# A change to a kernel

A Trainium2 kernel in Tile. Each change is traced through the code before it is run; then its result is given, and at the end why.

## The inputs

From the reference program:

~~~python
D_MODEL = 1024
BATCH = 1
SEQ = 1024
DEPTH = 1
DEC_BATCH = 8
DEC_SEQ = 4
PAST_LEN = 512
PAGE_SIZE = 128
MIX_WIDTH = D_MODEL
ATTN_WIDTH = MIX_WIDTH // 2
SSM_WIDTH = MIX_WIDTH - ATTN_WIDTH
HEAD_DIM = 64
N_HEADS = ATTN_WIDTH // HEAD_DIM
SSM_GROUP = 16
N_GROUPS = SSM_WIDTH // SSM_GROUP
STATE_DIM = 64
D_FF = 4 * D_MODEL
PLE_DIM = 256
Q_BLOCK = 128
IN_WIDTH = 3 * ATTN_WIDTH + N_HEADS + SSM_WIDTH
ALPHA = (2.0 * DEPTH) ** 0.25
BETA = (8.0 * DEPTH) ** -0.25
LN_EPS = 1e-5
FGATE_BIAS = 3.0
DT_MIN = 1e-3
DT_MAX = 1e-1
NEG_INF = -1e30
kernel_name = "fox_s5_parallel_heads_deepnorm_step"
~~~

The reference program's inputs, by name, type and shape:

~~~text
x_prompt: float32 [1, 1024, 1024]
x_sample: float32 [8, 4, 1024]
cache_k: float32 [1, 40, 128, 8, 64]
cache_v: float32 [1, 40, 128, 8, 64]
cache_logf: float32 [1, 40, 128, 8]
state_re: float32 [1, 8, 32, 64]
state_im: float32 [1, 8, 32, 64]
page_table: int32 [8, 4]
p_prompt: float32 [1, 1, 1024, 256]
p_sample: float32 [1, 8, 4, 256]
ln_in_g: float32 [1024]
ln_in_b: float32 [1024]
w_in: float32 [1, 1024, 2056]
b_f: float32 [1, 8]
lam_re: float32 [1, 32, 64]
lam_im: float32 [1, 32, 64]
log_dt: float32 [1, 32]
b_re: float32 [1, 32, 64, 16]
b_im: float32 [1, 32, 64, 16]
c_re: float32 [1, 32, 16, 64]
c_im: float32 [1, 32, 16, 64]
d_skip: float32 [1, 32, 16]
w_glu: float32 [1, 512, 512]
b_glu: float32 [1, 512]
w_out: float32 [1, 1024, 1024]
ln1_g: float32 [1, 1024]
ln1_b: float32 [1, 1024]
w_up: float32 [1, 1024, 4096]
w_down: float32 [1, 4096, 1024]
w_pe: float32 [1, 256, 1024]
w_pg: float32 [1, 1024, 1024]
b_pg: float32 [1, 1024]
ln2_g: float32 [1, 1024]
ln2_b: float32 [1, 1024]
~~~

## The kernel

This version passes the check below. Parts that the changes do not touch are left out, as marked.

~~~python
from contextlib import ExitStack
import numpy as np
import concourse.bass as bass
import concourse.tile as tile
from concourse import mybir
F32 = mybir.dt.float32
F32R = mybir.dt.float32r
I32 = mybir.dt.int32
U32 = mybir.dt.uint32
AF = mybir.ActivationFunctionType
ALU = mybir.AluOpType
AX = mybir.AxisListType
PSUM = bass.MemoryType.PSUM
DRAM = bass.MemoryType.DRAM
D = 1024
T = 1024
NS = 32
NT = T + NS
KD = D // 128
CH = NT // 3
HN = NT // 2
PC = NT // 4
H = 8
HD = 64
AW = 512
L = 8
NC = T // L
CB = NC + 8
NG = 32
GH = 16
FF = 4096
ALPHA = float(2.0 ** 0.25)
EPS = 1e-5
NEG = -1e30
TWO_PI = 6.283185307179586
MAGIC = 12582912.0
# ... lines 37 to 45 left out
    b4, h, q = r // 32, (r // 4) % 8, r % 4
# ... lines 47 to 60 left out
def fox_s5_step(tc, a, o):
    nc = tc.nc
    V, S, G, PE, SY = nc.vector, nc.scalar, nc.gpsimd, nc.tensor, nc.sync
    ctx = ExitStack()
    def pool(name, bufs=1, stack=ctx, side="left", space=None):
        if space is DRAM:
            return stack.enter_context(tc.tile_pool(name=name, bufs=bufs, space=space))
        kw = {} if space is None else {"space": space}
        return stack.enter_context(tc.tile_pool(name=name, bufs=bufs, side=side, reuse_waits="tile", **kw))
    def tt(e, out, x, y, op):
        e.tensor_tensor(out, x, y, op=op)
    def ts(e, out, x, s1, op0, s2=None, op1=None):
        if op1 is None:
            e.tensor_scalar(out, x, s1, None, op0=op0)
        else:
            e.tensor_scalar(out, x, s1, s2, op0=op0, op1=op1)
    def stt(out, x, s, y, op0, op1):
        V.scalar_tensor_tensor(out=out, in0=x, scalar=s, in1=y, op0=op0, op1=op1)
    def f(x):
        return x.bitcast(F32)
    MUL, ADD, SUB, MAX, MIN = ALU.mult, ALU.add, ALU.subtract, ALU.max, ALU.min
# ... lines 82 to 85 left out
    def psum(name, **bufs):
        if cur:
            cur["ctx"].close()
        cur["ctx"] = ExitStack()
        cur["pool"] = pool(name, stack=cur["ctx"], space=PSUM)
        cur["bufs"] = bufs
    def bank2(name, tag="w"):
        return cur["pool"].tile([128, 2, 512], F32, tag=tag, name=name, bufs=cur["bufs"][tag])
    def bank(name="x", tag="b"):
        return cur["pool"].tile([128, 512], F32, tag=tag, name=name, bufs=cur["bufs"][tag])
    psum("psA", w=2, f=4)
    cst = cp.tile([128, OM], F32, name="cst")
    ident = cst[:, IDENT:IDENT + 128]
    hd = dp.tile([NT, D], F32, name="hd")
    qd = dp.tile([2, AW, NT], F32, name="qd")
    kkd = dp.tile([2, AW, NT], F32, name="kkd")
    vd = dp.tile([NT, AW], F32, name="vd")
    mixd = dp.tile([D, NT], F32, name="mixd")
    ud = dp.tile([4, 128, L * CB], F32, name="ud")
    yd = dp.tile([4, 128, L * CB], F32, name="yd")
    kd = dp.tile([NG, GH, 128], F32, name="kd")
    rld = dp.tile([H, T], F32, name="rld")
    cad = dp.tile([H, 8, T], F32, name="cad")
    pfd = dp.tile([8, H, 512], F32, name="pfd")
    lfd = dp.tile([8, H, 4], F32, name="lfd")
    pcd = dp.tile([64, 512], F32, name="pcd")
    w_in = a["w_in"][0]
    tiles = [(i * 128, 128) for i in range(8)] + [(T, NS)]
    mh = cp.tile([128, 1], F32, name="mh")
    V.memset(mh, -0.5)
    def tok_rows(prompt, sample, t0, r):
        return prompt[t0:t0 + r] if t0 < T else sample
    x_p, x_s = a["x_prompt"][0], a["x_sample"].rearrange("b t d -> (b t) d")
    def col128(vec, n, name, p=cp):
        t = p.tile([128, n], F32, name=name)
        SY.dma_start(out=t, in_=vec.rearrange("(k p) -> p k", p=128))
        return t
    def bcast(vec, name, p):
        t = p.tile([128, D], F32, name=name)
        SY.dma_start(out=t, in_=vec.rearrange("(o d) -> o d", o=1).broadcast_to([128, D]))
        return t
    def split(x, hi, lo, e=V):
        S.copy(hi, x)
        tt(e, lo, x, f(hi), SUB)
    def fold(out, ps, p):
        x = p.tile([NS, 512], F32, tag="fold", name="fold", bufs=1)
        S.copy(x, ps[32:64])
        tt(V, out, x, ps[0:32], ADD)
    def newest(engine):
        return [i for i in nc.cur_bb.bb.instructions if i.engine == engine][-1]
    def load_w(ap, nk=8):
        raw = wp.tile([128, nk, 128], F32, tag="raw", name="raw", bufs=2)
        SY.dma_start(out=raw, in_=ap.rearrange("(k p) c -> p k c", p=128))
        hi = wp.tile([128, nk, 128], F32R, tag="whi", name="whi", bufs=2)
        lo = wp.tile([128, nk, 128], F32R, tag="wlo", name="wlo", bufs=2)
        S.copy(hi, raw)
        tt(V, lo, raw, f(hi), SUB)
        return hi, lo
    def mm3(outs, w, x, nk):
        whi, wlo = w
        xhi, xlo = x
        for out, c0, n in outs:
            for k in range(nk):
                for i, (wt, xt) in enumerate(((whi, xhi), (whi, xlo), (wlo, xhi))):
                    PE.matmul(out, lhsT=wt[:, k], rhs=xt[:, k, c0:c0 + n],
                              start=(k == 0 and i == 0), stop=(k == nk - 1 and i == 2))
    def dense(w, x, nk, n=CH, last=CH):
        p2, p1 = bank2("mm2"), bank("mm1")
        mm3([(p2[:, 0, :n], 0, n), (p2[:, 1, :n], n, n), (p1[:, :last], 2 * n, last)], w, x, nk)
        return p2[:, :, :n], p1[:, :last]
    def ln_norm(p, halves, r):
        st = p.tile([128, 2, 6], F32, tag="lnst", name="st", bufs=3)
        for j, x in enumerate(halves):
            V.bn_stats(out=st[:r, j, :], in_=x)
        mv = p.tile([128, 2], F32, tag="lnmv", name="mv", bufs=3)
        V.bn_aggr(out=mv[:r], in_=st[:r])
        rs = p.tile([128, 1], F32, tag="lnrs", name="rs", bufs=3)
        ts(V, rs[:r], mv[:r, 1:2], EPS, ADD)
        tt(G, rs[:r], rs[:r], mh[:r], ALU.pow)
        nb = p.tile([128, 1], F32, tag="lnnb", name="nb", bufs=3)
        stt(nb[:r], mv[:r, 0:1], -1.0, rs[:r], MUL, MUL)
        return nb, rs
    hctx = ExitStack()
    hp = pool("hT", stack=hctx)
    hhi = hp.tile([128, KD, NT], F32R, name="hhi")
    hlo = hp.tile([128, KD, NT], F32R, name="hlo")
    with ExitStack() as st0:
        lp = pool("ln0", stack=st0, side="right")
        def load_x(i):
            t0, r = tiles[i]
            xt = lp.tile([128, D], F32, tag="x", name="xt", bufs=4)
            SY.dma_start(out=xt[:r], in_=tok_rows(x_p, x_s, t0, r))
            return xt
        hts = []
        def prep(i):
            xt = xts[i] if i < len(xts) else load_x(i)
            r = tiles[i][1]
            nb, rs = ln_norm(lp, [xt[:r, :512], xt[:r, 512:]], r)
            ht = lp.tile([128, D], F32, tag="h", name="ht", bufs=3)
            S.activation(out=ht[:r], in_=xt[:r], func=AF.Identity, scale=rs[:r], bias=nb[:r])
            tt(V, ht[:r], ht[:r], g_b[:r], MUL)
            hr = lp.tile([128, D], F32, tag="hr", name="hr", bufs=4)
            tt(G if i else V, hr[:r], ht[:r], b_b[:r], ADD)
            hts.append(hr)
# ... lines 190 to 193 left out
        zero = lp.tile([128, 512], F32R, name="zero")
# ... lines 195 to 198 left out
        wvh = lp.tile([128, KD, AW], F32R, name="wvh")
        wvl = lp.tile([128, KD, AW], F32R, name="wvl")
        prep(0)
        for k in range(0, KD, 2):
            raw = lp.tile([128, 2, AW], F32, tag="rawv", name="rawv", bufs=4)
# ... lines 204 to 206 left out
        for i, (t0, r) in enumerate(tiles):
# ... lines 208 to 218 left out
            if thin:
                xx = lp.tile([128, KD, 2 * NS], F32R, name="xx")
# ... lines 221 to 234 left out
            vs = lp.tile([128, AW], F32, tag="v", name="vs", bufs=2)
# ... lines 236 to 255 left out
    with ExitStack() as st1:
# ... lines 257 to 259 left out
        def bc(x, shape, *axes):
            for ax in axes:
                x = x.unsqueeze(ax)
            return x.broadcast_to(shape)
        def small(name):
            return sc.tile([128, NG], F32, name=name)
        def flip(name="xps"):
            return bank(name, "f")
        lamt = sc.tile([64, 2, 64], F32, name="lamt")
# ... lines 269 to 273 left out
        lam = sc.tile([128, 2, NG], F32, name="lam")
# ... lines 275 to 278 left out
        def exp_acc(x, name):
            n, r, q = small(name + "n"), small(name + "r"), small(name + "q")
            ni = sc.tile([128, NG], I32, name=name + "i")
# ... lines 282 to 300 left out
        def wrap(x, name):
            n, r = small(name + "n"), small(name + "r")
            ts(V, n, x, 1.0 / TWO_PI, MUL, MAGIC, ADD)
            ts(V, n, n, MAGIC, SUB)
            stt(r, n, -C1, x, MUL, ADD)
            stt(r, n, -C2, r, MUL, ADD)
            stt(r, n, -C3, r, MUL, ADD)
            ts(V, r, r, 3.1415925, MIN, -3.1415925, MAX)
            return r
        hpi = sc.tile([128, 1], F32, name="hpi")
# ... lines 311 to 321 left out
        pr = sc.tile([128, 9, NG], F32, name="pr")
        pi = sc.tile([128, 9, NG], F32, name="pi")
# ... lines 324 to 327 left out
        ta = sc.tile([128, 4, NG], F32, name="ta")
# ... lines 329 to 353 left out
        bbr, bbi = (sc.tile(sh, F32, name=n) for n in ("bbr", "bbi"))
        bri = ep.tile([128, 2, NG, GH], F32, tag="e", name="bri")
        bre, bim = bri[:, 0], bri[:, 1]
        tc1 = ep.tile(sh, F32, tag="kt", name="tc1", bufs=1)
# ... lines 358 to 366 left out
        p1, p2 = (sc.tile([128, 9, NG], F32, name=n) for n in ("p1", "p2"))
        q1, q2 = (sc.tile([128, L, NG], F32, name=n) for n in ("q1", "q2"))
# ... lines 369 to 378 left out
        crr, cii = (sc.tile([128, NG, GH], F32, name=n) for n in ("crr", "cii"))
        for dst, nm in ((crr, "c_re"), (cii, "c_im")):
            ct = ep.tile([128, 4, 2, HD], F32, tag="e", name="ct")
# ... lines 382 to 387 left out
        h0 = sc.tile([128, 8, NG], F32, name="h0")
        h0w = sc.tile([128, 8, NG], F32, name="h0w")
        for dst, order in ((h0, ("state_re", "state_im")), (h0w, ("state_im", "state_re"))):
            t = ep.tile([128, 2, 2, HD], F32, tag="e", name="h0t")
# ... lines 392 to 397 left out
        fs = sc.tile([128, 8, NG], F32, name="fs")
        a4 = sc.tile([128, 2, NG], F32, name="a4")
# ... lines 400 to 406 left out
        hlast = sc.tile([128, NG], F32, name="hlast")
# ... lines 408 to 414 left out
        fr, fh, fl_ = (sc.tile([128, 16], F32, name=n) for n in ("fr", "fh_", "fl_"))
        fhr = sc.tile([128, 16], F32R, name="fhr")
        m8p = sc.tile([128, 16], F32, name="m8p")
# ... lines 418 to 426 left out
        def tables(m):
            tcos = sp.tile(sh, F32, tag="tcos", name="tcos")
            tsin = sp.tile(sh, F32, tag="tsin", name="tsin")
            q = slice(4 * m, 4 * m + 4)
            t1, t2 = (sp.tile(sh, F32, tag=n, name=n) for n in ("ra", "rb"))
            tt(V, t1, bc(fh[:, q], sh, 2), bc(iota, sh, 1), MUL)
            tt(V, t2, bc(fl_[:, q], sh, 2), bc(iota, sh, 1), MUL)
            n = sp.tile(sh, F32, tag="rc", name="rn")
# ... lines 435 to 444 left out
        dsk = sc.tile([128, 8], F32, name="dsk")
# ... lines 446 to 449 left out
        def operators(m):
            gs = slice(8 * m, 8 * m + 8)
            def outer(x, y, n):
                xb = x[:, gs].unsqueeze(2).broadcast_to([128, 8, n, GH])
                yb = y[:, :, gs].rearrange("p j g -> p g j").unsqueeze(3).broadcast_to([128, 8, n, GH])
                return xb, yb
            pt_ = sp.tile([128, 8, 9, GH], F32, tag="pts", name="pts", bufs=2)
            tmp = sp.tile([128, 8, 9, GH], F32, tag="cat", name="cat", bufs=1)
# ... lines 458 to 461 left out
            ab = sp.tile([128, 8, L, GH], F32, tag="ab", name="ab", bufs=1)
            abt = sp.tile([128, 8, L, GH], F32, tag="cat", name="abt", bufs=1)
# ... lines 464 to 466 left out
            q_ = sp.tile([128, 8, 128], F32, tag="qt", name="qt", bufs=2)
# ... lines 468 to 473 left out
            bs = sp.tile([128, 8, 32], F32, tag="bs", name="bs")
# ... lines 475 to 484 left out
            ks = sp.tile([128, 2, 128], F32, tag="ks", name="ks", bufs=1)
# ... lines 486 to 491 left out
            tp = sp.tile([128, 8, 128], F32, tag="toep", name="toep", bufs=2)
# ... lines 493 to 497 left out
        def chunks(w):
            for c in range(3):
                ps = bank("mmc", ptag[0])[:, :CH]
                mm3([(ps, c * CH, CH)], w, (hhi, hlo), KD)
                yield c, ps
        u_t = {}
        def project_u(m):
# ... lines 505 to 509 left out
            us = sp.tile([128, L, CB], F32, tag="us", name="us", bufs=1)
# ... lines 511 to 519 left out
            ut = sp.tile([128, 8, CB], F32, tag="ut", name="ut", bufs=2)
# ... lines 521 to 524 left out
        def mixer(m):
            ut, q_, pt_, tp = u_t.pop(m), qt.pop(m), pts.pop(m), toep.pop(m)
            q4 = slice(4 * m, 4 * m + 4)
            xs = sp.tile([128, 4, 2, CB], F32, tag="xs", name="xs")
# ... lines 529 to 540 left out
            xa, xb, ra, rb = (sp.tile(sh, F32, tag=n, name=n) for n in ("xa", "xb", "ra", "rb"))
# ... lines 542 to 547 left out
            rm = sp.tile(sh, F32, tag="rc", name="rm")
# ... lines 549 to 555 left out
            hs = sp.tile([128, 4, 2, NC + 1], F32, tag="hs", name="hs")
            G.memset(hs[:, :, :, 0:1], 0.0)
            ha, hb = (sp.tile(sh, F32, tag=n, name=n) for n in ("ra", "rb"))
            ra, rb = (sp.tile(sh, F32, tag=n, name=n) for n in ("rc", "rd"))
# ... lines 560 to 571 left out
            yg = sp.tile([128, 8, CB], F32, tag="us", name="yg")
# ... lines 573 to 591 left out
        idx = sc.tile([32, 1], I32, name="idx")
        SY.dma_start(out=idx, in_=pt32)
        pf = ep.tile([32, 128, H], F32, tag="e", name="pf")
        G.indirect_dma_start(out=pf.rearrange("n t h -> n (t h)"), out_offset=None,
                             in_=a["cache_logf"][0].rearrange("n t h -> n (t h)"),
                             in_offset=bass.IndirectOffsetOnAxis(ap=idx.bitcast(U32), axis=0))
        pfh = ep.tile([32, H, 128], F32, tag="e", name="pfh")
# ... lines 599 to 601 left out
        c2 = ep.tile([64, 2, 512], F32, tag="e", name="c2")
        SY.dma_start(out=c2[:, 0], in_=pfd.rearrange("b h t -> (b h) t"))
        G.memset(c2[:, 1], 1.0)
        pc = ep.tile([64, 512], F32, tag="e", name="pc")
        V.tensor_tensor_scan(out=pc, data0=c2[:, 1], data1=c2[:, 0], initial=0.0, op0=MUL, op1=ADD)
# ... lines 607 to 611 left out
        rawf = sp.tile([128, KD, H], F32, tag="ra", name="rawf")
        SY.dma_start(out=rawf, in_=w_in[:, 3 * AW:3 * AW + H].rearrange("(k p) c -> p k c", p=128))
        wf = sp.tile([128, KD, 40], F32R, tag="xs", name="wf")
# ... lines 615 to 617 left out
        bf = sc.tile([8, 1], F32, name="bf")
        SY.dma_start(out=bf, in_=a["b_f"].rearrange("o h -> h o"))
        fx = ep.tile([8, 3, CH], F32, tag="e", name="fx")
# ... lines 621 to 632 left out
        A, B, C, Dd = (sp.tile([128, 72], F32, tag=t, name=n) for n, t in
# ... lines 634 to 649 left out
        lf = ep.tile([8, NT], F32, tag="e", name="lf")
# ... lines 651 to 661 left out
        one = sp.tile([8, T], F32, tag="qt", name="one", bufs=2)
        G.memset(one, 1.0)
        c_ = ep.tile([8, T], F32, tag="e", name="csum")
        V.tensor_tensor_scan(out=c_, data0=one, data1=lf[:, 0:T], initial=0.0, op0=MUL, op1=ADD)
        cx = ep.tile([128, T], F32R, tag="e", name="cx")
# ... lines 667 to 673 left out
        ks_t = cp.tile([128, 4, NS], F32, name="kst")
        qs_t = cp.tile([128, 4, NS], F32, name="qst")
        def project_k(m):
            w = load_w(w_in[:, AW + 128 * m:AW + 128 * (m + 1)])
            ke = ep.tile([128, NT], F32, tag="e", name="ke")
            for c, ps in chunks(w):
                cs_ = slice(c * CH, (c + 1) * CH)
                kh = ep.tile([128, CH], F32R, tag="eh", name="kh")
                kl = ep.tile([128, CH], F32R, tag="el", name="kl")
# ... lines 683 to 689 left out
            for u in range(3):
                p2_ = flip()
                if u < 2:
                    kt = ep.tile([128, 4, 128], F32, tag="kt", name="kt", bufs=1)
# ... lines 694 to 700 left out
                else:
                    kt = ep.tile([NS, 128], F32, tag="kts", name="kts", bufs=1)
                    S.copy(kt, p2_[0:NS, 0:128])
                    SY.dma_start(out=a["o_ks"][:, cs_], in_=kt)
        def project_q(m):
            w = load_w(w_in[:, 128 * m:128 * (m + 1)])
            for c, ps in chunks(w):
                cs_ = slice(c * CH, (c + 1) * CH)
                qh = ep.tile([128, CH], F32R, tag="eh", name="qh")
                ql = ep.tile([128, CH], F32R, tag="el", name="ql")
                S.mul(qh, ps, -0.125)
                stt(ql, ps, -0.125, f(qh), MUL, SUB)
                SY.dma_start(out=qd[0, 128 * m:128 * m + 128, cs_], in_=f(qh))
                SY.dma_start(out=qd[1, 128 * m:128 * m + 128, cs_], in_=f(ql))
            tt(G, qs_t[:, m], f(qh[:, CH - NS:CH]), f(ql[:, CH - NS:CH]), ADD)
        def last_states():
            so = ep.tile([128, 4, 128], F32, tag="kt", name="so", bufs=1)
            ps = flip()
            for u in range(2):
                PE.transpose(ps[:, u * 128:u * 128 + 128], fs[:, 4 * u:4 * u + 4].rearrange("p b g -> p (b g)"), ident)
            PE.transpose(ps[0:NG, 256:384], hlast, ident)
            S.copy(so[:, 0:2].rearrange("p u c -> p (u c)"), ps[:, 0:256])
            S.copy(so[0:NG, 2], ps[0:NG, 256:384])
            for ri, nm in enumerate(("re", "im")):
                cs_ = slice(ri * 64, ri * 64 + 64)
                G.dma_start(out=a["o_s%ss" % nm].rearrange("(u b) g p -> (b g) u p", u=2), in_=so[:, 0:2, cs_])
                G.dma_start(out=a["o_s%sp" % nm], in_=so[0:NG, 2, cs_])
# ... lines 728 to 744 left out
    def slot(j, d=F32R):
        return (h1x, h1b)[j // 2].tile([128, 2 * L * CB], d, tag=f"u{j}", name="u", bufs=1)
    msk = aq_.tile([128, 512], F32, name="msk", bufs=1)
# ... lines 748 to 750 left out
    def loads(h):
        hs_ = slice(h * 64, h * 64 + 64)
        qa = aq_.tile([128, T], F32R, tag="qa", name="qa")
        qb = aq_.tile([68, T], F32R, tag="qb", name="qb")
        ka = aq_.tile([128, T], F32R, tag="ka", name="ka")
        kb = aq_.tile([68, T], F32R, tag="kb", name="kb")
# ... lines 757 to 764 left out
    def vload(h):
        vs_[h] = ap_.tile([128, 8, HD], F32, tag="vr", name="vr")
        SY.dma_start(out=vs_[h], in_=vd[0:T].rearrange("(i p) c -> p i c", p=128)[:, :, h * 64:h * 64 + 64])
    def weights(h):
        qa, qb, ka, kb = ins_.pop(h)
        nm = ap_.tile([128, 8], F32, tag="nm", name="nm")
        for i in range(8):
            W = 128 * (i + 1)
# ... lines 773 to 775 left out
            if nb == 2:
                nm1 = ap_.tile([128, 1], F32, tag="nm1", name="nm1")
# ... lines 778 to 788 left out
            pr_ = ap_.tile([128, 512 * nb], F32, tag=f"row{nb}", name="row", bufs=4)
# ... lines 790 to 794 left out
    def values(h):
        hs_ = slice(h * 64, h * 64 + 64)
        vr = vs_.pop(h)
        vv = ap_.tile([128, 8, 2, HD], F32R, tag="vv", name="vv")
        V.tensor_copy(vv[:, :, 0], vr)
        tt(G, vv[:, :, 1], vr, f(vv[:, :, 0]), SUB)
        for u in range(2):
            po = bank("po", "o")
            for j in range(4 * u + 4):
                i0 = max(j, 4 * u)
                n = 512 * (u + 1) - 128 * i0
                t = bank("tw", "t")[:, 0:n]
                for i in range(i0, 4 * u + 4):
                    PE.transpose(t[:, (i - i0) * 128:(i - i0) * 128 + 128], rows[h, i][:, j * 128:j * 128 + 128], ident)
                ph = ap_.tile([128, 512], F32R, tag="ph", name="ph", bufs=3)[:, 0:n]
                pl = ap_.tile([128, 512], F32R, tag="pl", name="pl", bufs=3)[:, 0:n]
                pe = ap_.tile([128, 512], F32, tag="pe", name="pe", bufs=4)[:, 0:n]
                S.copy(pe, t)
                V.tensor_copy(ph, pe)
                tt(G, pl, pe, f(ph), SUB)
                o = po[:, 512 - n:512]
                v = vv[:, j].rearrange("p a d -> p (a d)")
                PE.matmul(o, lhsT=v, rhs=ph, start=(j == 0), stop=False, skip_group_check=True)
                PE.matmul(o, lhsT=v, rhs=pl, start=False, stop=(j == 4 * u + 3), skip_group_check=True)
                yield
            ol = ap_.tile([64, 512], F32, tag="ol", name="ol", bufs=1)
            S.copy(ol, po[64:128])
            oh = ap_.tile([64, 512], F32, tag="oh", name="oh", bufs=2)
            tt(V, oh, po[0:64], ol, ADD)
            SY.dma_start(out=mixd[hs_, u * 512:u * 512 + 512], in_=oh)
    bg, bgt = [], [0.0, 0.0]
    def fill(t):
        bgt[1] += t
        while bg and bgt[0] < bgt[1]:
            x = next(bg[0], None)
            if x is None:
                bg.pop(0)
            else:
                bgt[0] += x
    def sample(bp):
        def page():
            t = bp.tile([128, AW], F32, tag="pg", name="pg", bufs=6)
            i, z = todo.pop(0)
            if z == "cache_k":
                pvs[i] = SY.value_load(idr[0:1, i:i + 1], min_val=0, max_val=a["cache_k"].shape[1] - 1)
            pv = pvs[i] if z == "cache_k" else pvs.pop(i)
            SY.dma_start(out=t, in_=a[z][0][bass.DynSlice(pv, 1)].rearrange("n t h d -> (n t) (h d)"))
            pages.append(t)
# ... lines 843 to 847 left out
        idr = bp.tile([1, 32], I32, name="idr", bufs=1)
# ... lines 849 to 853 left out
        l4 = bp.tile([64, 2, 4], F32, name="l4", bufs=1)
        SY.dma_start(out=l4[:, 0], in_=lfd.rearrange("b h t -> (b h) t"))
        G.memset(l4[:, 1], 1.0)
        V.tensor_tensor_scan(out=cc[:, 512:516], data0=l4[:, 1], data1=l4[:, 0], initial=0.0, op0=MUL, op1=ADD)
# ... lines 858 to 863 left out
        oT = bp.tile([128, 4, NS], F32, name="oT", bufs=1)
        pages, pvs = [], {}
        todo = [(16 * half + b4 * 4 + g, z) for half in range(2) for z in ("cache_k", "cache_v")
                for g in range(4) for b4 in range(4)]
        for _ in range(6 - 1):
            page()
        yield 0.0
        for half in range(2):
            sel = cst[0:64, SEL + half * 128:SEL + half * 128 + 128]
            ps = bank("ssm", "f")
            PE.matmul(ps, lhsT=sel, rhs=nc_[:, 0:512], start=True, stop=False, skip_group_check=True)
            for g in range(4):
                kT = slot(2 + g % 2, F32)[:, 0:2048].rearrange("p (a b c) -> p a b c", a=4, b=4)
                for b4 in range(4):
                    kp = pages.pop(0)
                    if todo:
                        page()
                    t = bank("tk", "f").rearrange("p (k c) -> p k c", k=4)
                    for hp_ in range(4):
                        PE.transpose(t[:, hp_], kp[:, hp_ * 128:hp_ * 128 + 128], ident)
                    if b4 % 2:
                        V.tensor_copy(kT[:, b4], t)
                    else:
                        S.copy(kT[:, b4], t)
                    yield 0.45
                for hp_ in range(4):
                    for b4 in range(4):
                        PE.matmul(ps[b4 * 32:b4 * 32 + 32, g * 128:g * 128 + 128], lhsT=qbd[:, half * 4 + b4, hp_],
                                  rhs=kT[:, b4, hp_], start=False, stop=(g == 3 and hp_ == 3),
                                  tile_position=(0, b4 * 32), skip_group_check=True)
                yield 0.95
            pn = bank("ssn", "f")[:, 0:8]
            PE.matmul(pn[:, 4:8], lhsT=sel, rhs=cc[:, 512:516], start=True, stop=False, skip_group_check=True)
            PE.matmul(pn[:, 0:4], lhsT=sel, rhs=nc_[:, 512:516], start=False, stop=False, skip_group_check=True)
            for b4 in range(4):
                rows = slice(b4 * 32, b4 * 32 + 32)
                b = half * 4 + b4
                for hp_ in range(4):
                    last = hp_ == 3 and b4 == 3
                    PE.matmul(pn[rows, 0:4], lhsT=qbd[:, b, hp_], rhs=ks_t[:, hp_, 4 * b:4 * b + 4], start=False,
                              stop=last, tile_position=(0, b4 * 32), skip_group_check=True)
            yield 0.9
            cq = bp.tile([128, 4], F32, tag="cq", name="cq")
            tt(V, cq, pn[:, 4:8], cst[:, QM:QM + 4], MUL)
            cq1 = bp.tile([128, 1], F32, tag="cq1", name="cq1")
# ... lines 909 to 911 left out
            nm = bp.tile([128, 1], F32, tag="nm", name="nm")
            V.tensor_reduce(out=nm, in_=p, axis=AX.X, op=MAX, negate=True)
            ll = bp.tile([128, 1], F32, tag="ll", name="ll")
            S.activation(out=p, in_=p, func=AF.Exp, bias=nm, accum_out=ll)
            V.reciprocal(ll, ll)
            ts(V, p, p, ll, MUL)
            yield 0.0
            t = bank("tpp", "f")
            for g in range(4):
                PE.transpose(t[:, g * 128:g * 128 + 128], p[:, g * 128:g * 128 + 128], ident)
            S.copy(pT.rearrange("p g c -> p (g c)"), t)
            pe = bp.tile([128, 8, 4], F32, tag="pe", name="pe")
# ... lines 924 to 927 left out
            pnT = bp.tile([32, 128], F32, tag="pnT", name="pnT")
            S.copy(pnT, t[0:32, 0:128])
            yield 0.6
            po = bank("po", "f")
            for g in range(5):
                vps = [pages.pop(0) for b4 in range(4)] if g < 4 else [vsm] * 4
                for b4 in range(4):
                    rows = slice(b4 * 32, b4 * 32 + 32)
                    PE.matmul(po[rows], lhsT=pT[:, g, rows] if g < 4 else pnT[:, rows], rhs=vps[b4],
                              start=(g == 0), stop=(g == 4), tile_position=(0, b4 * 32), skip_group_check=True)
                for _ in range(4):
                    if todo:
                        page()
                yield 0.95
            om = bp.tile([128, AW], F32, tag="om", name="om", bufs=1)
            tt(V, om, po, om_c, MUL)
            t = bank("tpo", "f")
            for hp_ in range(4):
                PE.matmul(t[:, hp_ * 16:hp_ * 16 + 16], lhsT=om[:, hp_ * 128:hp_ * 128 + 128],
                          rhs=cst[:, OS:OS + 16], start=(hp_ == 0), stop=(hp_ == 3), skip_group_check=True)
            yield 0.3
            S.copy(oT[:, :, half * 16:half * 16 + 16], t[:, 0:64].rearrange("p (k c) -> p k c", k=4))
        SY.dma_start(out=mixd[0:AW, T:NT].rearrange("(k p) c -> p k c", p=128), in_=oT)
    NB = L * CB
    ys = []
    for n in range(2):
        gp.tile([128, NB], F32, tag="sg", name="sg", bufs=2)
    gp.tile([128, NT], F32, tag="mo", name="mo")
    def load_y(m):
        t = gp.tile([128, NB], F32, tag="yf", name="yf", bufs=4)
        if m < 3:
            SY.dma_start(out=t, in_=yd[m])
        else:
            for g in range(8):
                SY.dma_start(out=t[g * 16:g * 16 + 16].rearrange("p (l c) -> p l c", l=L),
                             in_=yd[m].rearrange("(l h) (g c) -> g h l c", l=L, g=8)[g])
        ys.append(t)
    def glu():
        def load_g(m):
            raw, hi, lo = (wp.tile([128, 4, 256], d, tag=t, name=t, bufs=2)
                           for t, d in (("raw", F32), ("whi", F32R), ("wlo", F32R)))
            SY.dma_start(out=raw, in_=a["w_glu"][0][:, 256 * m:256 * m + 256].rearrange("(k p) c -> p k c", p=128))
            split(raw, hi, lo, V)
            return hi, lo
        w = [load_g(0), load_g(1)]
        yield 0.0
        y = []
        for m in range(4):
            if m % 2 == 0:
                sl = [slot(m + j).rearrange("p (m n) -> p m n", m=2) for j in range(2)]
            y.append([x[:, m % 2] for x in sl])
            split(ys[m], *y[m])
            yield 0.0
        for m in range(4):
            hi, lo = (x[:, :, m % 2 * 128:m % 2 * 128 + 128] for x in w[m // 2])
            sg = gp.tile([128, NB], F32, tag="sg", name="sg", bufs=2)
# ... lines 984 to 991 left out
            for (c0, n), ps in zip(cuts, pgs):
                if m:
                    ps = bank("mmg", "f")
                    for k in range(4):
                        for i, (wt, xt) in enumerate(((hi, 0), (hi, 1), (lo, 0))):
                            PE.matmul(ps[:, :n], lhsT=wt[:, k], rhs=y[k][xt][:, c0:c0 + n], start=(k == 0 and i == 0), stop=(k == 3 and i == 2))
                S.activation(out=sg[:, c0:c0 + n], in_=ps[:, :n], func=AF.Tanh, scale=0.5, bias=bglu[:, m:m + 1])
                yield 1.85 if m else 0.0
            ts(V, sg, sg, 0.5, MUL, 0.5, ADD)
            mo = gp.tile([128, NT], F32, tag="mo", name="mo")
            yv = yf.rearrange("p (l c) -> p c l", l=L)
            sv = sg.rearrange("p (l c) -> p c l", l=L)
            tt(V, mo[:, 0:T].rearrange("p (c l) -> p c l", l=L), yv[:, 0:NC], sv[:, 0:NC], MUL)
            tt(V, mo[:, T:NT].rearrange("p (b t) -> p b t", t=4), yv[:, NC:CB, 4:8], sv[:, NC:CB, 4:8], MUL)
            SY.dma_start(out=mixd[AW + 128 * m:AW + 128 * m + 128], in_=mo)
        gctx.close()
    ahead = (x for h in range(H) for x in weights(h))
    def steps(n):
        for _ in range(n):
            next(ahead, None)
# ... lines 1012 to 1019 left out
    lsum = ap_.tile([128, H, 12], F32, name="lsum", bufs=1)
    fill(1e-3)
    vload(0)
    for i in range(4):
        steps(1)
        fill(5)
        if i == 1:
            loads(1)
    for h in range(H - 1):
        for j, _ in enumerate(values(h)):
            if j < 4 or j % 2:
                steps(1)
            fill(.08 if h < 4 else .3)
            if j == 2:
                vload(h + 1)
            if j == 3 and h + 2 < H:
                loads(h + 2)
    vals = values(H - 1)
    for j in range(4):
        next(vals)
        steps(1)
        fill(.3)
# ... lines 1042 to 1047 left out
    def load_wo(k, p, q, e=V):
        hi, lo = (p.tile([128, D], F32R, name=f"wo{n}{k}") for n in "hl")
        raw = q.tile([128, D], F32, tag="raw" if q is wp else "z", name="rawo", bufs=2 if q is wp else 3)
        SY.dma_start(out=raw, in_=a["w_out"][0][k * 128:(k + 1) * 128])
        split(raw, hi, lo, e)
        wo[k] = hi, lo
    for k in range(4, 8):
# ... lines 1055 to 1058 left out
    def load_mx(i):
        mx = wp.tile([128, KD, 128], F32, tag="raw", name="mx", bufs=2)
        t0, r = tiles[i]
        SY.dma_start(out=mx[:, 4:8, :r], in_=mixv[:, 4:8, t0:t0 + r])
        return mx, [wp.tile([128, KD, 128], F32R, tag=t, name=t, bufs=2) for t in ("whi", "wlo")]
    def half(i, k0):
# ... lines 1065 to 1071 left out
        lo = mh_[:, ks_, r:2 * r] if t0 == T else ml_[:, ks_, :r]
        tt(V, lo, mx[:, ks_, :r], f(mh_[:, ks_, :r]), SUB)
        for k in range(k0, k0 + 4):
            for c, ps in enumerate(pss[i]):
                cs_ = slice(c * 512, (c + 1) * 512)
                for j, (x, w) in enumerate(((mh_, wo[k][0]), (mh_, wo[k][1]), (ml_, wo[k][0]))):
                    if t0 == T:
                        if j < 2:
                            n = 2 * r - r * j
                            PE.matmul(ps[:n], lhsT=x[:, k, :n], rhs=w[:, cs_], start=(k == 4 and j == 0), stop=(k == 3),
                                      skip_group_check=True)
                        continue
# ... lines 1084 to 1086 left out
    def load_rb(i, rb=None):
        t0, r = tiles[i]
        if t0 < T:
            rb = wop.tile([128, 4, 128], F32, tag="rb", name="rb", bufs=2) if rb is None else rb
            rbs[i] = rb
            for j in range(2):
                SY.dma_start(out=rb[j * 64:j * 64 + 64, :, :r],
                             in_=rld.rearrange("(k j) t -> j k t", j=2)[j:j + 1, :, t0:t0 + r].broadcast_to([64, 4, r]))
    def load_at(i):
        t0, r = tiles[i]
        mx = mxs[i][0]
        SY.dma_start(out=mx[:, 0:4, :r], in_=mixv[:, 0:4, t0:t0 + r])
        if t0 < T:
            rb = rbs.pop(i)
            tt(V, mx[:, 0:4, :r], mx[:, 0:4, :r], rb[:, :, :r], MUL)
    rl = ap_.tile([128, H, 8], F32, name="rl", bufs=1)
# ... lines 1103 to 1106 left out
    rlt = ap_.tile([64, 128], F32, name="rlt", bufs=1)
    S.copy(rlt, t)
    SY.dma_start(out=rld.rearrange("h (i c) -> (h i) c", c=128), in_=rlt)
    for i in range(2):
        load_rb(i, ap_.tile([128, 512], F32, tag="row1", name="rb", bufs=4).rearrange("p (k n) -> p k n", k=4))
# ... lines 1112 to 1127 left out
    ub = {(kh, 0): [h1p.tile([128, 4, HN], F32R, name=f"u{n}{kh}") for n in "hl"] for kh in range(2)}
    pend = []
    def gate(w, th, tag):
        pss = []
        for c in range(2):
            ps = bank("mmg", tag)[:, 0:PC]
            for k in range(KD):
                xh, xl = (x[:, k % 4, c * PC:(c + 1) * PC] for x in ub[k // 4, th])
                for n, (wt, xt) in enumerate(((w[0], xh), (w[0], xl), (w[1], xh))):
                    PE.matmul(ps, lhsT=wt[:, k], rhs=xt, start=(k == 0 and n == 0), stop=(k == KD - 1 and n == 2))
            pss.append(ps)
        return pss
    def finish():
        z, t0, r = pend.pop(0)
        u_ = op.tile([128, KD, 128], F32, tag="u", name="u", bufs=1)
# ... lines 1143 to 1160 left out
    for n, i in enumerate(order):
        t0, r = tiles[i]
        ht = op.tile([128, D], F32, tag="ht", name="ht")
# ... lines 1164 to 1176 left out
        z = op.tile([128, D], F32, tag="z", name="z", bufs=3)
# ... lines 1178 to 1195 left out
    accd = [dp.tile([128, NT], F32, name=f"accd{i}") for i in range(KD)]
    gd = [dp.tile([128, 7 if i < FF // 512 - 1 else 4, 2, HN], F32, name=f"gd{i}") for i in range(FF // 512)]
    tctx = ExitStack()
    tp_ = pool("comb", stack=tctx, side="right")
    tb = {j: [tp_.tile([128, 4, HN], F32R, name=f"t{n}{j}") for n in "hl"] for j in (3, 0, 1, 2)}
    with ExitStack() as st1:
        pp = pool("gate", stack=st1)
        def load_we(m):
            raw, hi, lo = (pp.tile([128, 2, 128], d, tag=n, name=n, bufs=2) for n, d in (("wer", F32), ("weh", F32R), ("wel", F32R)))
            SY.dma_start(out=raw, in_=a["w_pe"][0][:, 128 * m:128 * m + 128].rearrange("(k p) c -> p k c", p=128))
            split(raw, hi, lo)
            return hi, lo
        pet = [pp.tile([128, 2, NT], F32R, name=f"pet{n}") for n in "hl"]
        def embed():
            praw = [wp.tile([128, 4, 256], F32, tag="raw", name="praw", bufs=2) for j in range(2)]
            ps_ = pp.tile([NS, 256], F32, name="ps_")
# ... lines 1212 to 1222 left out
        for m in range(8):
            w = load_w(a["w_pg"][0][:, 128 * m:128 * m + 128]) if m > 1 else wg[m]
            if m < 4:
                x, y = [pp.tile([128, 2, HN], F32, tag=f"x{j}", name="x") for j in range(2)]
            sg = pp.tile([128, NT], F32, tag="sg", name="sgp", bufs=2)
# ... lines 1228 to 1238 left out
            h1 = pp.tile([128, 2, HN], F32, tag="h1", name="h1t", bufs=1)
# ... lines 1240 to 1258 left out
    def sums(p, x11, x12, x21, x22, n):
        s1, s2, s3, s4 = (p.tile([128, 4 if p is up_ else n, 128], F32, tag=f"s{j}", name="s")[:, 0:n] for j in range(4))
        tt(G, s1, x21, x22, ADD)
        tt(G, s2, s1, x11, SUB)
        tt(G, s3, x11, x21, SUB)
        tt(G, s4, x12, s2, SUB)
        return s1, s2, s3, s4
    def ring(p, x, n, bufs, e=V):
        x_ = p.tile([128, 2, 4 if p is up_ else n, 128], F32R, tag="a", name="a", bufs=bufs)[:, :, 0:n]
        split(x, x_[:, 0], x_[:, 1], e)
        return x_[:, 0], x_[:, 1]
    def wraw():
        return (wp.tile([128, 8, 128], d, tag=t, name=t, bufs=2)
                for t, d in (("raw", F32), ("whi", F32R), ("wlo", F32R)))
    def product(ps, w, x, n, start):
        for k in range(n):
            for j, (wt, xt) in enumerate(((w[0], x[0]), (w[0], x[1]), (w[1], x[0]))):
                for p in range(2):
                    PE.matmul(ps[:, p, :PC], lhsT=wt[:, k], rhs=xt[:, k, p * PC:(p + 1) * PC],
                              start=(start and k == 0 and j == 0), stop=(k == n - 1 and j == 2), skip_group_check=True)
    psum("psU", a=1, c=1, b=2)
    xs_ = (ub[0, 0], tb[1], ub[1, 0], tb[0], tb[2], ub[1, 1], tb[3])
    NP_ = FF // 256
    NG_ = NP_ // 2
    P1, P6, P7, P5, P2, P3, P4, P8 = range(8)
    pacc, gn = {}, [0]
    dnctx = ExitStack()
    def xslot():
        n = (6, 7, 0, 1, 8, 9, 2, 3, 10, 11, 4, 5)[gn[0] % 12]
        gn[0] += 1
        return dn.tile([128, 2, 2, HN], F32R, tag=f"x{n}", name="x")
    def put(gr, c):
        xx = xslot()
        SY.dma_start(out=f(xx[:, 1]), in_=gd[gr][:, c])
        yield
        S.copy(xx[:, 0], f(xx[:, 1]))
        tt(V, xx[:, 1], f(xx[:, 1]), f(xx[:, 0]), SUB)
        yield xx[:, 0], xx[:, 1]
    PO = (P1, P2, P3, P5, P7, P6, P4)
    def q(x, fh, dh):
        return x.rearrange("p (f k h) c -> p f k h c", f=2, k=2)[:, fh, :, dh]
    def dload(gr, m, w=None):
        raw, hi, lo = w or wraw()
        for j, z in enumerate((2 * gr, 2 * gr + NP_)):
            for dh in range(2):
                d0 = (4 * dh + m) * 128
                SY.dma_start(out=q(raw, j, dh),
                             in_=a["w_down"][0][z * 128:z * 128 + 256, d0:d0 + 128].rearrange("(k p) c -> p k c", p=128))
        return raw, hi, lo
    def accload(m):
        for u in range(2):
            SY.dma_start(out=pacc[m][:, P2 + 2 * u:P4 + 2 * u], in_=accd[m + 4 * u].rearrange("p (a n) -> p a n", a=2))
    def dsums(p, w, bufs, ss=None):
        raw, hi, lo = w
        if ss is None:
            ss = sums(p, q(raw, 0, 0), q(raw, 1, 0), q(raw, 0, 1), q(raw, 1, 1), 2)
        s4, s1, s3, s2 = (ring(p, ss[j], 2, bufs, G) for j in (3, 0, 2, 1))
        x11, x12, x22 = ((q(hi, fh, dh), q(lo, fh, dh)) for fh, dh in ((0, 0), (1, 0), (1, 1)))
        return (P1, x11), (P2, x12), (P3, s4), (P5, s1), (P7, s3), (P6, s2), (P4, x22)
    with ExitStack() as st1:
        up_ = pool("up", stack=st1)
        up_.tile([128, 4, HN], F32, tag="e4", name="e4")
        for _ in range(2):
            up_.tile([128, KD, 128], F32, tag="raw", name="raw1", bufs=2)
        for n in ("p1", "p5", "u2", "v"):
            up_.tile([128, HN], F32, tag=n, name=n)
        for j in range(4):
            up_.tile([128, 4, 128], F32, tag=f"s{j}", name="s")
        for _ in range(5):
            up_.tile([128, 2, 4, 128], F32R, tag="a", name="a", bufs=5)
        for i in range(NP_):
            r0, hi, lo = wraw()
            p1, p5, u2, v = (up_.tile([128, HN], F32, tag=n, name=n) for n in ("p1", "p5", "u2", "v"))
            c4, e4 = (up_.tile([128, 4, HN], F32, tag=n, name=n) for n in ("c4", "e4"))
            r1 = up_.tile([128, KD, 128], F32, tag="raw", name="raw1", bufs=2)
# ... lines 1334 to 1344 left out
            def pv_(x):
                return x.rearrange("p (a n) -> p a n", a=2)
# ... lines 1347 to 1396 left out
            pacc[0] = dn.tile([128, 4 * L * CB], F32, name="pacc0")[:, 0:8 * HN].rearrange("p (j n) -> p j n", j=8)
            for n in range(12):
                dn.tile([128, 2, 2, HN], F32R, tag=f"x{n}", name="x")
# ... lines 1400 to 1406 left out
            with tc.manual_schedule(engines={mybir.EngineType.Activation, mybir.EngineType.DVE}):
                for c in "wp4ps5p6ppppab":
                    if c == "p":
                        xs_[PO[len(xs_)]] = next(st.pop(0))
                    elif c == "w":
                        split(*w)
                        ss = sums(up_, *(q(w[0], fh, dh) for fh, dh in ((0, 0), (1, 0), (0, 1), (1, 1))), 2)
                    elif c == "s":
# ... lines 1415 to 1425 left out
    pacc.update({m: pap.tile([128, 8, HN], F32, name=f"pacc{m}") for m in (1, 2, 3)})
    acc = [pacc[m % 4][:, P2 + m // 4 * 2:P4 + m // 4 * 2].rearrange("p a n -> p (a n)") for m in range(KD)]
    def combine(m):
        x = pacc[m]
        for n, (o, z) in enumerate(((P6, P1), (P2, P1), (P3, P5), (P7, P6), (P3, P6), (P4, P7), (P8, P5), (P8, P7))):
            tt((V, G, G, V, V, V, G, G)[n], x[:, o], x[:, o], x[:, z], ADD)
    def combine_dma(m, step):
        x = pacc[m]
        for o0, o1, z in (((P6, P2, P1), (P3, P8, P5)), ((P7, P3, P6),), ((P4, P8, P7),))[step]:
            G.dma_start(out=x[:, o0:o1 + 1:o1 - o0], in_=x[:, z].unsqueeze(1).broadcast_to([128, 2, HN]), accum_op=ADD)
    for gr in range(NG_ - 1):
# ... lines 1437 to 1441 left out
        for m in range(4):
            if gr or m:
                if gr == 0:
                    accload(m)
                split(*wn)
                ws = dsums(dw, wn, 4)
            if gr == NG_ - 2:
                for j in range(m):
                    combine_dma(j, m - 1 - j)
            if gr and m == 0:
                with tc.issue_after(newest(mybir.EngineType.Activation)):
                    for j in (P6, P4):
                        xs_[j] = next(xs_[j])
            for x in due:
# ... lines 1456 to 1464 left out
            with ExitStack() as st1:
# ... lines 1466 to 1469 left out
                else:
                    wn = w1
            for n, (j, w) in enumerate(ws):
                ps = bank2("pd", "b")
                product(ps, w, xs_[j], 2, True)
                o = pacc[m][:, j].rearrange("p (a n) -> p a n", a=2)
                if gr == 0 and j < P2:
                    S.copy(o, ps[:, :, :PC])
                else:
                    tt(V, o, ps[:, :, :PC], o, ADD)
                if m == 3 and n < 2 and st:
                    nx.append(st.pop(0))
                    next(nx[-1])
# ... lines 1483 to 1490 left out
    for m in range(4):
# ... lines 1492 to 1495 left out
        raw, hi, lo = dload(NG_ - 1, m, w) if m else wn
        split(raw, hi, lo, G if m == 3 else V)
        ws.append([[(q(hi, fh, dh), q(lo, fh, dh)) for fh in range(2)] for dh in range(2)])
    psum("psL", w=3, b=2)
    with ExitStack() as st1:
        lp = pool("ln2", 2, stack=st1)
        gb = f(xslot()).rearrange("p a k n -> p (a k n)")[:, 0:2 * D].rearrange("p (a n) -> p a n", a=2)
        for j, x in enumerate((a["ln2_g"][0], a["ln2_b"][0])):
            SY.dma_start(out=gb[:, j, 0:D], in_=x.rearrange("(o d) -> o d", o=1).broadcast_to([128, D]))
        g_b, b_b = gb[:, 0, 0:D], gb[:, 1, 0:D]
        late, zs = [], []
        for c0, c1, ts_ in ((792, NT, (7, 8)), (HN, 792, (5, 6)), (256, HN, (2, 3, 4)), (0, 256, (0, 1))):
            th = c0 // HN
            pst = [bank2("psf") for i in ts_]
            st = [lp.tile([128, 2, 6], F32, tag=f"st{n}", name="st") for n in range(len(ts_))]
            def transposes(k):
                for i, ps, x in zip(ts_, pst, st):
                    t0, r = tiles[i]
                    PE.transpose(ps[:r, k // 4, (k % 4) * 128:(k % 4) * 128 + 128], acc[k][:, t0:t0 + r], ident)
                    if k % 4 == 3:
                        V.bn_stats(out=x[:r, k // 4, :], in_=ps[:r, k // 4])
            ms = (0, 4, 1, 5, 2, 6, 3, 7) if c1 == NT else range(KD)
            mst = ExitStack()
            if c1 == NT:
                mst.enter_context(tc.manual_schedule(engines={mybir.EngineType.DVE}))
            for n, m in enumerate(ms):
                ps = bank("mml")[:, :c1 - c0]
                for fh in range(2):
                    w, x = ws[m % 4][m // 4][fh], xs_[th][fh]
                    for k in range(2):
                        for j, (wt, xt) in enumerate(((w[0], x[0]), (w[0], x[1]), (w[1], x[0]))):
                            PE.matmul(ps, lhsT=wt[:, k], rhs=xt[:, k, c0 - th * HN:c1 - th * HN],
                                      start=(fh + k + j == 0), stop=(fh + k == 2 and j == 2))
                o = acc[m][:, c0:c1]
                tt(V, o, ps, o, ADD)
                if c1 == NT and n == 1:
                    combine_dma(2, 2)
                if c1 == NT and n == 4:
                    combine(3)
                if n > 1:
                    transposes(ms[n - 2])
            transposes(ms[KD - 2])
            transposes(ms[KD - 1])
            mst.close()
            nr = []
            for i, x in zip(ts_, st):
                r = tiles[i][1]
                mv, rs, nb = (lp.tile([128, n], F32, tag=f"{t}{i % 3}", name=t) for t, n in (("mv", 2), ("rs", 1), ("nb", 1)))
# ... lines 1544 to 1563 left out
                    def affine(z=z, o=o, r=r):
                        for h in range(2):
                            d = slice(512 * h, 512 * h + 512)
                            tt(V, z[:r, d], z[:r, d], g_b[:r, d], MUL)
                            tt(G, z[:r, d], z[:r, d], b_b[:r, d], ADD)
                        SY.dma_start(out=o, in_=z[:r])
# ... lines 1570 to 1587 left out
_INS = ["x_prompt", "x_sample", "cache_k", "cache_v", "cache_logf", "state_re", "state_im", "page_table",
# ... lines 1589 to 1591 left out
_OUTS = [("o_yp", (T, D), (1, T, D)), ("o_ys", (NS, D), (8, 4, D)),
# ... lines 1593 to 1596 left out
def kernel(**inputs):
# ... lines 1598 to 1601 left out
    for name in _INS + ["consts"]:
# ... lines 1603 to 1606 left out
        a[name] = nc.dram_tensor(f"in_{name}_dram", x.shape, mybir.dt.from_np(x.dtype), kind="ExternalInput").ap()
    for name, shape, _ in _OUTS:
        a[name] = nc.dram_tensor(f"out_{name}_dram", shape, F32, kind="ExternalOutput").ap()
# ... lines 1610 to 1614 left out
~~~

## The check

Each version is built for the chip and then run in the instruction-level simulator with its race detector on. The run must end, and the outputs must be finite and agree with the reference within bounds. A version can fail by a data race, a semaphore race, a deadlock, NaN or inf, wrong values, a read of memory that it has not written, or a refusal by the build. The simulator fills memory that was never written with NaN and refuses most reads of bytes that still belong to an earlier tile. Tile gives a tile its slot at its first write; tiles of one tag take their slots in the order in which the code first writes them, while other ready work may be reordered; a deadlock over slots is found when the kernel is built.

## Change 1, to the kernel above

~~~diff
--- before.py
+++ after.py
@@ -887,7 +887,7 @@
                         S.copy(kT[:, b4], t)
                     yield 0.45
                 for hp_ in range(4):
-                    for b4 in range(4):
+                    for b4 in reversed(range(4)):
                         PE.matmul(ps[b4 * 32:b4 * 32 + 32, g * 128:g * 128 + 128], lhsT=qbd[:, half * 4 + b4, hp_],
                                   rhs=kT[:, b4, hp_], start=False, stop=(g == 3 and hp_ == 3),
                                   tile_position=(0, b4 * 32), skip_group_check=True)
@@ -931,14 +931,14 @@
             po = bank("po", "f")
             for g in range(5):
                 vps = [pages.pop(0) for b4 in range(4)] if g < 4 else [vsm] * 4
-                for b4 in range(4):
+                for b4 in reversed(range(4)):
                     rows = slice(b4 * 32, b4 * 32 + 32)
                     PE.matmul(po[rows], lhsT=pT[:, g, rows] if g < 4 else pnT[:, rows], rhs=vps[b4],
                               start=(g == 0), stop=(g == 4), tile_position=(0, b4 * 32), skip_group_check=True)
                 for _ in range(4):
                     if todo:
                         page()
-                yield 0.95
+                yield 1.9
             om = bp.tile([128, AW], F32, tag="om", name="om", bufs=1)
             tt(V, om, po, om_c, MUL)
             t = bank("tpo", "f")
@@ -1029,7 +1029,7 @@
         for j, _ in enumerate(values(h)):
             if j < 4 or j % 2:
                 steps(1)
-            fill(.08 if h < 4 else .3)
+            fill(.35 if h < 4 else .6)
             if j == 2:
                 vload(h + 1)
             if j == 3 and h + 2 < H:
@@ -1038,7 +1038,7 @@
     for j in range(4):
         next(vals)
         steps(1)
-        fill(.3)
+        fill(.6)
     steps(1)
     qctx.close()
     h1p = pool("h1", stack=h1ctx, side="right")
@@ -1425,10 +1425,10 @@
     pap = pool("pacc", stack=dctx)
     pacc.update({m: pap.tile([128, 8, HN], F32, name=f"pacc{m}") for m in (1, 2, 3)})
     acc = [pacc[m % 4][:, P2 + m // 4 * 2:P4 + m // 4 * 2].rearrange("p a n -> p (a n)") for m in range(KD)]
-    def combine(m):
+    def combine(m, n):
         x = pacc[m]
-        for n, (o, z) in enumerate(((P6, P1), (P2, P1), (P3, P5), (P7, P6), (P3, P6), (P4, P7), (P8, P5), (P8, P7))):
-            tt((V, G, G, V, V, V, G, G)[n], x[:, o], x[:, o], x[:, z], ADD)
+        for o, z in ((P6, P1), (P2, P1), (P7, P6), (P3, P5), (P3, P6), (P4, P7), (P8, P5), (P8, P7))[2 * n:2 * n + 2]:
+            tt(V, x[:, o], x[:, o], x[:, z], ADD)
     def combine_dma(m, step):
         x = pacc[m]
         for o0, o1, z in (((P6, P2, P1), (P3, P8, P5)), ((P7, P3, P6),), ((P4, P8, P7),))[step]:
@@ -1494,7 +1494,7 @@
             x = xslot().rearrange("p a k n -> p (a k n)")
             w = f(rws[m - 2]), *(x[:, z * 1024:z * 1024 + 1024].rearrange("p (k c) -> p k c", c=128) for z in range(2))
         raw, hi, lo = dload(NG_ - 1, m, w) if m else wn
-        split(raw, hi, lo, G if m == 3 else V)
+        split(raw, hi, lo)
         ws.append([[(q(hi, fh, dh), q(lo, fh, dh)) for fh in range(2)] for dh in range(2)])
     psum("psL", w=3, b=2)
     with ExitStack() as st1:
@@ -1508,13 +1508,15 @@
             th = c0 // HN
             pst = [bank2("psf") for i in ts_]
             st = [lp.tile([128, 2, 6], F32, tag=f"st{n}", name="st") for n in range(len(ts_))]
+            left = [4, 4]
             def transposes(k):
+                left[k // 4] -= 1
                 for i, ps, x in zip(ts_, pst, st):
                     t0, r = tiles[i]
                     PE.transpose(ps[:r, k // 4, (k % 4) * 128:(k % 4) * 128 + 128], acc[k][:, t0:t0 + r], ident)
-                    if k % 4 == 3:
+                    if left[k // 4] == 0:
                         V.bn_stats(out=x[:r, k // 4, :], in_=ps[:r, k // 4])
-            ms = (0, 4, 1, 5, 2, 6, 3, 7) if c1 == NT else range(KD)
+            ms = (0, 4, 1, 5, 3, 7, 2, 6) if c1 == NT else range(KD)
             mst = ExitStack()
             if c1 == NT:
                 mst.enter_context(tc.manual_schedule(engines={mybir.EngineType.DVE}))
@@ -1530,8 +1532,8 @@
                 tt(V, o, ps, o, ADD)
                 if c1 == NT and n == 1:
                     combine_dma(2, 2)
-                if c1 == NT and n == 4:
-                    combine(3)
+                if c1 == NT and n < 4:
+                    combine(3, n)
                 if n > 1:
                     transposes(ms[n - 2])
             transposes(ms[KD - 2])
~~~

### Trace

**Step 1. Hunks in order.**
- Score matmuls: `b4` runs 3,2,1,0 into quadrants of `ps` (tag `f`), reading `qbd` and `kT`.
- Value matmuls: `b4` reversed into `po[rows]`. The yield after each `g` goes from 0.95 to 1.9.
- `fill(.08/.3)` becomes `fill(.35/.6)`, and the final `fill(.3)` becomes `.6`. This moves the background instructions within the trace order.
- `combine(m)` becomes `combine(m, n)`: pairs on `pacc[m]`, all on V, with two pairs reordered.
- Last down weights: the `split` for m=3 moves from G to V.
- New list `left`, and a `bn_stats` condition using it. `ms` becomes (0,4,1,5,3,7,2,6). `combine(3, n)` runs at n=0..3.

**Step 2. Does the reversed score order break accumulation?** The opener is `PE.matmul(ps, lhsT=sel, ... start=True)`, covering all 128 partitions and 512 columns. After it, every matmul has `start=False`. For g=0, hp_=0 the first write is now partitions 96..127, columns 0..127, then 64..95, and so on down to 0..31. The opener set every quadrant's bits, so each write adds. A middle trip, g=2 hp_=1, adds the same four operands. In the last trip, g=3 hp_=3, `stop` holds for all four `b4`. `kT[:, b4]` is filled for all four before the loop, so b4=3 has its data. Each element still receives its sums in the same g, hp_ order, because `b4` only selects a quadrant.

**Step 3. Can `start=True` in `po` erase a neighbour?** At g=0 the order is rows 96..127, 64..95, 32..63, 0..31, each with `start`. The Trainium skill's PSUM page says a first matmul clears bits only for the bank times the quadrants it writes. Each group is exactly one quadrant, so nothing else is cleared. At g=1..4 all four add. `vps` is popped in ascending order before the loop and indexed by `b4`, so page b4=3 still meets `pT[:, g, 96:128]`. For g=4, `vsm` and `pnT` pair by rows. All four tiles start at row 0 and differ only in column, so no different row tiles meet in this bank.

**Step 4. Where does the background now run?** One half of `sample`, visible yields, before: 16·0.45 + 4·0.95 + 0.9 + 0.6 + 5·0.95 + 0.3 = 17.55, so 35.1 for both. After: 22.3 per half, so 44.6. Foreground budget before: 0.001 + 20 + 48·0.08 + 36·0.3 + 4·0.3 = 35.841. After: 0.001 + 20 + 16.8 + 21.6 + 2.4 = 60.801.

`glu` starts in the first fill, `fill(1e-3)`, before and after the change. Could something `glu` needs be traced later than that? The lines from `lsum` through the value loops are printed. They hold only `vload`, `loads`, `steps` and `fill`; no `load_y` or bias load sits there. Whatever fills `ys` and `bglu` is therefore ahead of `lsum`. Those lines are left out and unchanged.

**Step 5. Does `glu` finish before `qctx.close()`, so that `gctx.close()` runs in stack order?** NB = 8·136 = 1088 columns need at least three pieces of at most 512. With three, `glu` costs 4·1.39 + 3·3·1.85 = 22.21. It is exhausted once the budget passes 22.21, now in h=0 (20.001 + 7·0.35 = 22.451) and before in h=2 (20.001 + 28·0.08 = 22.241). `gctx.close()` is thus still before `qctx.close()`, as before. `cuts` itself is in a left-out line; more pieces would only increase the total.

**Step 6. Can the earlier `glu` lock slots?** It takes `wp` tags raw/whi/wlo, two each, filled by `load_g(0)` and `load_g(1)`. The printed foreground code in this stretch (`values`, `vload`) takes none of them. `glu` takes the slots `u0..u3` before `sample` starts, since `bg[0]` is exhausted before `bg.pop(0)`. `glu`'s readers of u2,u3 are therefore traced earlier than `kT` and can release. For m=0 each `activation` is followed by a yield of 0.0, so the three are traced without foreground tiles between them. For m≥1 each `mmg` bank is read by the `activation` before the yield. Later users, `load_mx` and `load_wo`, find nothing of `glu` remaining, as before. The `weights` body is partly left out; what it holds across its own yields does not change. No cycle appears in the printed lines.

**Step 7. Is the new `combine` order equivalent?** New list: P6+=P1, P2+=P1 | P7+=P6, P3+=P5 | P3+=P6, P4+=P7 | P8+=P5, P8+=P7. P7 still reads the updated P6. P4 and P8 read the updated P7. P3 gets P5 and then P6, as before. The slices `[2*n:2*n+2]` for n=0..3 are [0:2], [2:4], [4:6], [6:8], so all eight entries run exactly once. Operands are `[128, HN]` fp32 in SBUF starting at partition 0, legal for V and in equal quadrants. The two-input mismatch hang does not apply. A one-argument call in the left-out lines cannot be checked; every printed call passes two arguments.

**Step 8. Is `combine(3)` complete before `pacc[3]` is used?** `acc[3]` is indices 4:6 (P2,P3) and `acc[7]` is 6:8 (P4,P8). In `ms`, m=3 is at n=4 and m=7 at n=5. The four parts are traced at n=0,1,2,3 after each add, so they precede both. Transposes of 3 come at n=6 and of 7 after the loop. `manual_schedule` keeps DVE in that order, and each DVE instruction depends only on earlier-traced work: the n=2 `mml` bank waits for the n=0 add, which lies ahead of it. No circular wait forms with b=2.

**Step 9. `combine_dma(2, 2)` against the later m=2.** It adds P7 into P4,P8, that is `acc[6]`, which is now at n=7 instead of n=5. `acc[2]` is at n=6. Tile derives the waits from tile accesses, and an accumulating DMA has to be finished before another access. The add at n=7 reads and writes the same bytes, so the dependency is traced. The distance only grows.

**Step 10. Could `bn_stats` read an unfinished bank?** `left` is [4,4] for each column range. First range, transposed order 0,4,1,5,3,7,2,6: `left[0]` goes 3,2,1,0, zero at k=2; `left[1]` reaches zero at k=6. k=3 writes columns 384..511 before k=2 writes 256..383, and `bn_stats` follows k=2, so all 512 columns are there. With the old `k % 4 == 3` test it would have read early; the counter prevents that. In the other ranges, order 0..7 hits zero at 3 and 7. The decrement stands outside the tile loop, so all token tiles of a range see zero. The closure finds its own iteration's list.

**Step 11. `split(raw, hi, lo)` on V for m=3.** S writes `hi`, then V subtracts into the F32R `lo`, the path m=0..2 already use. `ws[3]` is first consumed at n=4 instead of n=6, and its writers are all traced before `psum("psL")`. The `rws` lines are left out; that buffer is unchanged.

**Step 12. Weighing.** No fault was found. The riskiest new access is the `bn_stats` read under the permuted `ms`, closed by `if left[k // 4] == 0`. Next is the trace shift, which leaves `gctx.close()` on the same side of `qctx.close()`. Residual doubt sits in the left-out lines around `bg`. The forecast is that the version passes.

Verdict before the run: it passes the check (chance of passing: 85 in 100).

### Result

The version passed the check. It also gave the right result on a Trainium2 chip.

## Why change 1 passed

A near version read memory that it had not written, or went out of bounds:

~~~text
RuntimeError: Attempt to read data for psum tensor psf_16142 (id: 762) accessed memory that's potentially conflicting with
  - tk_5809 (line 95, 
~~~

From that version to this one:

~~~diff
--- before.py
+++ after.py
@@ -1509,9 +1509,11 @@
             pst = [bank2("psf") for i in ts_]
             st = [lp.tile([128, 2, 6], F32, tag=f"st{n}", name="st") for n in range(len(ts_))]
+            left = [4, 4]
             def transposes(k):
+                left[k // 4] -= 1
                 for i, ps, x in zip(ts_, pst, st):
                     t0, r = tiles[i]
                     PE.transpose(ps[:r, k // 4, (k % 4) * 128:(k % 4) * 128 + 128], acc[k][:, t0:t0 + r], ident)
-                    if k % 4 == 3:
+                    if left[k // 4] == 0:
                         V.bn_stats(out=x[:r, k // 4, :], in_=ps[:r, k // 4])
             ms = (0, 4, 1, 5, 3, 7, 2, 6) if c1 == NT else range(KD)
~~~

The easiest place to break was the LayerNorm statistics in the first column range, under `ms = (0, 4, 1, 5, 3, 7, 2, 6)`. Here k=3 is transposed into columns 384..511 of its `psf` half before k=2 fills 256..383; k=7 and k=6 repeat this in the other half.

With `if k % 4 == 3`, `bn_stats` reads all 512 columns while 128 are unwritten in this tile. The near version keeps that test beside the permuted `ms`. Its message, a read of `psf_16142` conflicting with `tk_5809`, fits: the unfilled columns still belong to an older PSUM tile. The message names no column, so 256..383 (or its twin in half 1) is likely.

`left = [4, 4]` with `if left[k // 4] == 0` delays the read to k=2 and k=6, the fourth transpose of each half. In the ranges with `range(KD)` the zero still falls at 3 and 7. The deciding rule comes from the check's text and the message: most reads of bytes that still belong to an earlier tile are refused.

The rest holds: `combine(3, n)` covers all eight sums at n=0..3, before m=3 at n=4 and m=7 at n=5, and the reversed `b4` loops only reorder separate quadrants.

The trace in hindsight. The forecast was right. Step 10 decided it: it named the early read under the old test, which is what the near version did. Step 8 has one false detail: "of 7 after the loop". `transposes(ms[n - 2])` at n=7 takes ms[5]=7, inside the loop; only 2 and 6 follow it. The conclusion stands, since m=7 is added at n=5. Recounted and right: 35.1 and 44.6, 35.841 and 60.801. Steps 4, 5, 6 and 11 rested partly on left-out lines: extra yields in `sample` or `glu`, the filling of `ys`, `cuts` and `bglu`, and `rws`. The pass settles the doubt around `bg` for this version.

To carry over. When a change permutes the order in which parts of a PSUM tile are written, check that the whole-bank read fires after the last part in the new order, not on a fixed index that was last in the old one.
